# A change to a kernel

A Trainium2 kernel in Tile for eight cores. Each change is traced through the code before it is run; then its result is given, and at the end why.

## The inputs

From the reference program:

~~~python
D_MODEL = 1024
BATCH = 1
SEQ = 512
DEPTH = 1
D_MIX = D_MODEL
HEAD_DIM = 64
RWKV_HEADS = 6
D_RWKV = RWKV_HEADS * HEAD_DIM
DECAY_LORA = 64
AAA_LORA = 64
GATE_LORA = 128
RWKV_LNX_EPS = 64e-5
MOBA_HEADS = 6
D_MOBA = MOBA_HEADS * HEAD_DIM
MOBA_BLOCK = 256
MOBA_TOPK = 3
MOBA_QCHUNK = 32
GMLP_GROUPS = 4
D_GMLP = GMLP_GROUPS * HEAD_DIM
GMLP_CHUNK = 128
D_FF = ((8 * D_MODEL // 3 + 255) // 256) * 256
NORM_EPS = 1e-6
A_COLS = 3 * D_RWKV + DECAY_LORA + AAA_LORA + GATE_LORA
B_COLS = 3 * D_MOBA
C_COLS = 2 * D_GMLP
D_IN = A_COLS + B_COLS + C_COLS
kernel_name = "hymba_rwkv7_moba_gmlp_block"
_first_inputs = setup_float32
_narrow_inputs = setup_float32
~~~

The reference program's inputs, by name, type and shape, before any split over the cores:

~~~text
x: bfloat16 [1, 512, 1024]
pre_mix_g: bfloat16 [1, 1024]
w_in: bfloat16 [1, 1024, 3072]
rwkv_mu: bfloat16 [1, 1408]
rwkv_w0: bfloat16 [1, 384]
rwkv_w2: bfloat16 [1, 64, 384]
rwkv_a0: bfloat16 [1, 384]
rwkv_a2: bfloat16 [1, 64, 384]
rwkv_g2: bfloat16 [1, 128, 384]
rwkv_k_k: bfloat16 [1, 384]
rwkv_k_a: bfloat16 [1, 384]
rwkv_r_k: bfloat16 [1, 6, 64]
rwkv_lnx_g: bfloat16 [1, 384]
rwkv_lnx_b: bfloat16 [1, 384]
gmlp_ln_g: bfloat16 [1, 256]
gmlp_ln_b: bfloat16 [1, 256]
gmlp_w_s: bfloat16 [1, 4, 128, 128]
gmlp_b_s: bfloat16 [1, 4, 128]
w_out: bfloat16 [1, 1024, 1024]
post_mix_g: bfloat16 [1, 1024]
pre_ffn_g: bfloat16 [1, 1024]
w_ffn_in: bfloat16 [1, 1024, 5632]
w_ffn_out: bfloat16 [1, 2816, 1024]
post_ffn_g: bfloat16 [1, 1024]
~~~

## The kernel

This version passes the check below.

~~~python
import math
from contextlib import ExitStack
import concourse.bass as bass
from concourse import mybir
BF = mybir.dt.bfloat16
F32 = mybir.dt.float32
AF = mybir.ActivationFunctionType
OP = mybir.AluOpType
AX = mybir.AxisListType
ALL = [list(range(8))]
def input_shard_spec():
    return {"w_ffn_out": (None, ("core_a", "core_b", "hbm"), None)}
def kernel(tc, ins, outs):
    nc = tc.nc
    V, S, P, T = nc.vector, nc.scalar, nc.gpsimd, nc.tensor
    with (
        ExitStack() as stack,
        tc.sbuf_pool(name="sb", bufs=1) as sb,
        tc.psum_pool(name="pa", bufs=3) as pa,
        tc.psum_pool(name="pb", bufs=2) as pb,
        tc.psum_pool(name="pd", bufs=1) as pd,
        tc.psum_pool(name="pc", bufs=2) as pc,
    ):
        def bank(pool, shape=None, dt=F32):
            return pool.tile(shape or [128, 512], dt, name="bank")
        def tl(name, shape, dt=BF, tag=None):
            return sb.tile(shape, dt, name=name, tag=tag or name)
        x_in = ins["x"][0]
        w_in = ins["w_in"][0]
        xs = [tl(f"x{i}", [128, 1024]) for i in range(4)]
        gcol = tl("gcol8", [8, 128])
        nc.sync.dma_start(out=xs[0][:], in_=x_in[0:128, :])
        nc.scalar.dma_start(out=xs[1][:], in_=x_in[128:256, :])
        nc.sync.dma_start(out=xs[2][:], in_=x_in[256:384, :])
        nc.scalar.dma_start(out=gcol[:], in_=ins["pre_mix_g"].rearrange("l (k p) -> (l k) p", p=128))
        nc.sync.dma_start(out=xs[3][:], in_=x_in[384:512, :])
        ident = tl("ident", [128, 128])
        V.memset(ident[:], 1.0)
        P.affine_select(out=ident[:], in_=ident[:], pattern=[[-1, 128]], compare_op=OP.is_equal, fill=0.0, base=0, channel_multiplier=1)
        mhalf = tl("mhalf", [128, 4], F32)
        V.memset(mhalf[:], -0.5)
        gpat = tl("gpat", [128, 3], F32)
        V.memset(gpat[:], 0.5)
        V.memset(gpat[:, 1:2], 0.0)
        prm = tl("prm", [32, 128])
        V.memset(prm[:], 0.0)
        pidp = nc.gpsimd.partition_id()
        tri = tl("tri", [128, 2, 128])
        V.memset(tri[:], 1.0)
        low = tl("low", [128, 128])
        V.memset(low[:], 1.0)
        blk8 = tl("blk8", [128, 128])
        V.memset(blk8[:], 1.0)
        cbias = tl("cbias", [128, 128])
        V.memset(cbias[:], 0.0)
        hT = tl("hT", [128, 8, 513])
        V.memset(hT[:, :, 0:1], 0.0)
        ones2 = tl("ones2", [128, 2])
        V.memset(ones2[:], 0.0)
        V.memset(ones2[0:64, 0:1], 1.0)
        V.memset(ones2[64:128, 1:2], 1.0)
        ones64 = tl("ones64", [128, 64])
        V.memset(ones64[:], 1.0)
        ones4 = tl("ones4", [4, 128])
        V.memset(ones4[:], 1.0)
        hsel = tl("hsel", [128, 2, 128])
        V.memset(hsel[:], 0.0)
        V.memset(hsel[:, 0, 0:64], 1.0)
        V.memset(hsel[:, 1, 64:128], 1.0)
        L = tl("L", [128, 4, 65], F32)
        lmask = tl("lmask", [128, 4, 65])
        V.memset(lmask[:], 1.0)
        V.memset(lmask[:, :, 0:1], 0.0)
        dz = tl("dz", [128, 4, 65], F32)
        V.memset(dz[:, :, 0:1], 0.0)
        rk_flat = ins["rwkv_r_k"].rearrange("l h d -> l (h d)")
        mu = ins["rwkv_mu"]
        def prow(eng, row, ap):
            n = ap.shape[0]
            eng.dma_start(
                out=prm[row : row + n, :].rearrange("p (a c) -> p a c", a=2),
                in_=ap.unsqueeze(1).broadcast_to([n, 2, 64]),
            )
        prow(nc.sync, 3, mu[:, 1152:1280].rearrange("l (s c) -> (l s) c", s=2))
        wl = tl("wl", [128, 8, 256])
        nc.sync.dma_start(out=wl[:, :, 0:128], in_=w_in[:, 1152:1280].rearrange("(k p) c -> p k c", p=128))
        nc.sync.dma_start(out=prm[5:6, :], in_=mu[:, 1280:1408])
        hsp = bass.ds(nc.gpsimd.snap((pidp % 6) * 64), 64)
        prow(P, 0, mu[:, 0:1152].rearrange("l (s c) -> (l s) c", s=3)[:, hsp])
        prow(P, 8, ins["rwkv_k_k"][:, hsp])
        prow(P, 6, ins["rwkv_w0"][:, hsp])
        prow(P, 7, ins["rwkv_a0"][:, hsp])
        pid = nc.sync.partition_id()
        hd = nc.sync.snap((pid % 6) * 64)
        hs = bass.ds(hd, 64)
        def wcols(name, segs):
            width = sum(n for _, n in segs)
            t = tl(name, [128, 8, width])
            o = 0
            for start, n in segs:
                nc.sync.dma_start(
                    out=t[:, :, o : o + n],
                    in_=w_in[:, bass.ds(start, n)].rearrange("(k p) c -> p k c", p=128),
                )
                o += n
            return t
        w_k = wcols("w_k", [(384 + hd, 64)])
        w_r = wcols("w_r", [(0 + hd, 64)])
        prow(nc.sync, 9, ins["rwkv_k_a"][:, hs])
        prow(nc.sync, 10, rk_flat[:, hs])
        w_v = wcols("w_v", [(768 + hd, 64), (1408 + 768 + hd, 64)])
        wa2 = tl("wa2", [128, 2, 64])
        for e in range(2):
            nc.sync.dma_start(out=wa2[64 * e : 64 * e + 64, 0, :], in_=ins["rwkv_w2"][0][:, hs])
        for e in range(2):
            nc.sync.dma_start(out=wa2[64 * e : 64 * e + 64, 1, :], in_=ins["rwkv_a2"][0][:, hs])
        w_q = wcols("w_q", [(1408 + hd, 64), (1408 + 384 + hd, 64)])
        nc.sync.dma_start(out=wl[:, :, 128:256], in_=w_in[:, 1280:1408].rearrange("(k p) c -> p k c", p=128))
        g2 = tl("g2", [128, 64])
        nc.sync.dma_start(out=g2[:], in_=ins["rwkv_g2"][0][:, hs])
        lng = tl("lng", [128, 2, 64])
        nc.sync.dma_start(out=lng[:, 0, :], in_=ins["rwkv_lnx_g"][:, hs].broadcast_to([128, 64]))
        nc.sync.dma_start(out=lng[:, 1, :], in_=ins["rwkv_lnx_b"][:, hs].broadcast_to([128, 64]))
        wg = tl("wg", [128, 8, 384])
        gm = nc.sync.snap((pid % 2) * 128)
        for o, start in enumerate([gm + 2560, gm + 2816, 2944 - gm]):
            nc.sync.dma_start(out=wg[:, :, 128 * o : 128 * o + 128], in_=w_in[:, bass.ds(start, 128)].rearrange("(k p) c -> p k c", p=128))
        def rsqrt(name, ss, scale, eps, n=1):
            t = tl(name, [128, n], F32)
            V.tensor_scalar(out=t[:], in0=ss, scalar1=scale, scalar2=eps, op0=OP.mult, op1=OP.add)
            r = tl(name + "r", [128, n], F32)
            P.tensor_tensor(out=r[:], in0=t[:], in1=mhalf[:, 0:n], op=OP.pow)
            return r
        gps = bank(pc, [128, 8], BF)
        T.transpose(gps[:], gcol[:], ident[0:8, 0:8])
        gpre = tl("gpre", [128, 8], F32)
        ssx = tl("ssx", [128, 4, 2], F32)
        sq = tl("sqs", [128, 1, 1024])
        rt = tl("rt", [128, 4], F32)
        ri = tl("ri", [128, 4], F32)
        hps = [[bank(pa), bank(pa), bank(pa), bank(pd)], None]
        def h_tile(i):
            if i == 2:
                hps[1] = [bank(pb), bank(pb), bank(pc), bank(pc)]
            dg = tl(f"dg{i}", [128, 128])
            V.tensor_scalar(out=dg[:], in0=ident[:], scalar1=ri[:, i : i + 1], scalar2=32.0, op0=OP.mult, op1=OP.mult)
            for k in range(8):
                o = 256 * (k % 2) + 128 * (i % 2)
                T.matmul(hps[i // 2][k // 2][:, o : o + 128], xs[i][:, 128 * k : 128 * k + 128], dg[:], start=True, stop=True)
        def h_evac(u):
            for j in range(4):
                src = hps[u][j][:].rearrange("p (k t) -> p k t", k=2)
                dst = hT[:, 2 * j : 2 * j + 2, 1 + 256 * u : 257 + 256 * u]
                if j % 2 == 0:
                    V.tensor_tensor(out=dst, in0=src, in1=gpre[:, 2 * j : 2 * j + 2].unsqueeze(2).broadcast_to([128, 2, 256]), op=OP.mult)
                else:
                    for k in range(2):
                        S.activation(out=dst[:, k], in_=src[:, k], func=AF.Copy, scale=gpre[:, 2 * j + k : 2 * j + k + 1])
        def square(i):
            S.activation(out=sq[:, 0, 0:400], in_=xs[i][:, 0:400], func=AF.Square, accum_out=ssx[:, i, 0:1])
            V.tensor_tensor_reduce(out=sq[:, 0, 400:1024], in0=xs[i][:, 400:1024], in1=xs[i][:, 400:1024], scale=1.0, scalar=0.0, op0=OP.mult, op1=OP.add, accum_out=ssx[:, i, 1:2])
        def rinv(i):
            V.tensor_scalar(out=rt[:, i : i + 1], in0=ssx[:, i, 0:1], scalar1=ssx[:, i, 1:2], scalar2=1024e-6, op0=OP.add, op1=OP.add)
            P.tensor_tensor(out=ri[:, i : i + 1], in0=rt[:, i : i + 1], in1=mhalf[:, 0:1], op=OP.pow)
        mgb = tl("mgb", [128, 2, 2, 64])
        mlow = tl("mlow", [128, 2, 64])
        m8 = tl("m8", [128, 64])
        mn8 = tl("mn8", [128, 64])
        i2 = tl("i2", [128, 64])
        with tc.manual_schedule(engines={mybir.EngineType.DVE, mybir.EngineType.Pool}):
            square(0)
            square(1)
            rinv(0)
            square(2)
            rinv(1)
            h_tile(0)
            square(3)
            rinv(2)
            h_tile(1)
            rinv(3)
            h_tile(2)
            V.tensor_copy(out=gpre[:], in_=gps[:])
            h_evac(0)
            h_tile(3)
            h_evac(1)
            P.affine_select(out=tri[:, 0, :], in_=tri[:, 0, :], pattern=[[1, 128]], compare_op=OP.is_gt, fill=0.0, base=0, channel_multiplier=-1)
            P.affine_select(out=tri[:, 1, :], in_=tri[:, 1, :], pattern=[[1, 128]], compare_op=OP.is_ge, fill=0.0, base=0, channel_multiplier=-1)
            P.affine_select(out=low[:], in_=low[:], pattern=[[-1, 128]], compare_op=OP.is_gt, fill=0.0, base=0, channel_multiplier=1)
            b8v = blk8[:].rearrange("p (b j) -> p b j", j=8)
            P.affine_select(out=b8v, in_=b8v, pattern=[[-8, 16], [0, 8]], compare_op=OP.is_ge, fill=0.0, base=0, channel_multiplier=1)
            P.affine_select(out=b8v, in_=b8v, pattern=[[8, 16], [0, 8]], compare_op=OP.is_ge, fill=0.0, base=7, channel_multiplier=-1)
            P.affine_select(out=cbias[:], in_=cbias[:], pattern=[[-1, 128]], compare_op=OP.is_ge, fill=-1e30, base=0, channel_multiplier=1)
            for p in range(2):
                q = slice(64 * p, 64 * p + 64)
                P.tensor_copy(out=mgb[q, 0, :, :], in_=tri[q, :, q])
                P.tensor_copy(out=mgb[q, 1, :, :], in_=tri[q, :, q])
                P.tensor_copy(out=mlow[q, 0, :], in_=low[q, q])
                P.tensor_copy(out=mlow[q, 1, :], in_=low[q, q])
                P.tensor_copy(out=m8[q, :], in_=blk8[q, q])
                P.tensor_copy(out=i2[q, :], in_=ident[q, q])
            P.tensor_scalar(out=mn8[:], in0=m8[:], scalar1=-1.0, scalar2=1.0, op0=OP.mult, op1=OP.add)
        gsel = tl("gsel", [128, 2], F32)
        nc.sync.dma_start(out=gsel[:], in_=gpat[:, bass.ds((pid // 2) % 2, 2)])
        hq = tl("hq", [128, 8, 128])
        nc.sync.dma_start(out=hq[:], in_=hT[:, :, bass.ds((pid // 2) * 128 + 1, 128)])
        wsp = tl("wsp", [128, 2, 128])
        nc.sync.dma_start(out=wsp[:], in_=ins["gmlp_w_s"][0][bass.ds((pid % 2) * 2, 2)].rearrange("g t s -> t g s"))
        gl = tl("gl", [128, 2, 128])
        gm_pool = nc.gpsimd.snap((pidp % 2) * 128)
        gcl = tl("gcl", [128, 1], F32)
        nc.gpsimd.dma_start(out=gcl[:], in_=ins["gmlp_ln_g"][:, bass.ds(gm_pool, 128)].rearrange("l c -> c l"))
        nc.sync.dma_start(out=gl[:, 1, :], in_=ins["gmlp_ln_b"][:, bass.ds(gm, 128)].broadcast_to([128, 128]))
        bsp = tl("bsp", [128, 128])
        for e in range(2):
            nc.sync.dma_start(out=bsp[64 * e : 64 * e + 64, :], in_=ins["gmlp_b_s"][0][bass.ds((pid % 2) * 2 + e, 1)].broadcast_to([64, 128]))
        wo = tl("wo", [128, 8, 1024])
        w_out = ins["w_out"][0]
        nc.sync.dma_start(out=wo[0:64, 0:6, :], in_=w_out[0:384, :].rearrange("(r p) c -> p r c", p=64))
        nc.sync.dma_start(out=wo[64:128, 0:6, :], in_=w_out[384:768, :].rearrange("(r p) c -> p r c", p=64))
        nc.sync.dma_start(out=wo[:, 6:8, :], in_=w_out[768:1024, :].rearrange("(r p) c -> p r c", p=128))
        xo = tl("xo", [128, 2, 256])
        for q in range(4):
            nc.sync.dma_start(
                out=xo[32 * q : 32 * q + 32, :, :],
                in_=x_in.rearrange("(a s) c -> s a c", a=2)[bass.ds(pid * 32, 32), :, 256 * q : 256 * q + 256],
            )
        grow = tl("grow", [4, 3, 256])
        for j, nm in enumerate(["post_mix_g", "pre_ffn_g", "post_ffn_g"]):
            nc.sync.dma_start(out=grow[:, j, :], in_=ins[nm].rearrange("l (q c) -> (l q) c", q=4))
        wf = tl("wf", [128, 8, 2, 352])
        for e in range(2):
            nc.sync.dma_start(
                out=wf[:, :, e, :],
                in_=ins["w_ffn_in"][0][:, bass.ds(2816 * e + pid * 352, 352)].rearrange("(k p) c -> p k c", p=128),
            )
        wd = tl("wd", [128, 3, 1024])
        nc.sync.dma_start(out=wd[:, 0:2, :], in_=ins["w_ffn_out"][0][0:256, :].rearrange("(k p) c -> p k c", p=128))
        nc.sync.dma_start(out=wd[0:96, 2, :], in_=ins["w_ffn_out"][0][256:352, :])
        pps = bank(pc, [128, 32], BF)
        T.transpose(pps[:], prm[:], ident[0:32, 0:32])
        pcol = tl("pcol", [128, 32], F32)
        V.tensor_copy(out=pcol[:], in_=pps[:])
        V.memset(pcol[64:128, 2:3], 0.0)
        omu = tl("omu", [128, 6], F32)
        V.tensor_scalar(out=omu[:], in0=pcol[:, 0:6], scalar1=-1.0, scalar2=1.0, op0=OP.mult, op1=OP.add)
        half = tl("half", [128, 2], F32)
        V.tensor_scalar(out=half[:], in0=pcol[:, 6:8], scalar1=0.5, scalar2=None, op0=OP.mult)
        hka = tl("hka", [128, 2], F32)
        V.tensor_scalar(out=hka[:, 0:1], in0=pcol[:, 9:10], scalar1=0.5, scalar2=None, op0=OP.mult)
        V.tensor_scalar(out=hka[:, 1:2], in0=pcol[:, 9:10], scalar1=-0.5, scalar2=1.0, op0=OP.mult, op1=OP.add)
        k_k = pcol[:, 8:9]
        r_k = pcol[:, 10:11]
        def split_proj(w, cs, row):
            ps = bank(pa)
            for k in range(8):
                for e in range(2):
                    T.matmul(ps[64 * e : 64 * e + 64, 0:257], w[:, k, cs], hT[:, k, 256 * e : 256 * e + 257], start=(k == 0), stop=(k == 7))
            return ps
        def split_shift(ps, row):
            t = tl(f"sp{row}", [128, 256])
            S.activation(out=t[:], in_=ps[:, 1:257], func=AF.Copy, scale=omu[:, row : row + 1])
            o = tl(f"so{row}", [128, 256])
            V.scalar_tensor_tensor(out=o[:], in0=ps[:, 0:256], scalar=pcol[:, row : row + 1], in1=t[:], op0=OP.mult, op1=OP.add)
            return o
        def full_proj(pool, w, cs):
            ps = bank(pool)
            for k in range(8):
                T.matmul(ps[:], w[:, k, cs], hT[:, k, 1:513], start=(k == 0), stop=(k == 7))
            return ps
        def full_shift(ps, row):
            t = tl(f"fp{row}", [128, 512])
            S.activation(out=t[:], in_=ps[:], func=AF.Copy, scale=omu[:, row : row + 1])
            V.scalar_tensor_tensor(out=t[:, 1:512], in0=ps[:, 0:511], scalar=pcol[:, row : row + 1], in1=t[:, 1:512], op0=OP.mult, op1=OP.add)
            return t
        c64 = slice(0, 64)
        wps = split_proj(wl, c64, 3)
        kps = split_proj(w_k, c64, 1)
        wdx = split_shift(wps, 3)
        adp = split_proj(wl, slice(64, 128), 4)
        thw = tl("thw", [128, 256])
        S.activation(out=thw[:], in_=wdx[:], func=AF.Tanh)
        kx = split_shift(kps, 1)
        sqk = tl("sqk", [128, 256])
        S.activation(out=sqk[:], in_=kx[:], func=AF.Square, scale=k_k)
        rps = split_proj(w_r, c64, 0)
        zps = bank(pc, [128, 256])
        for e in range(2):
            q = slice(64 * e, 64 * e + 64)
            T.matmul(zps[q, :], wa2[q, 0, :], thw[q, :], start=True, stop=True)
        adx = split_shift(adp, 4)
        nps = bank(pc, [128, 4])
        for f in range(2):
            T.matmul(nps[:, 2 * f : 2 * f + 2], sqk[:, 128 * f : 128 * f + 128], ones2[:], start=True, stop=True)
        nmx = tl("nmx", [128, 4], F32)
        V.tensor_scalar(out=nmx[:], in0=nps[:], scalar1=1e-24, scalar2=None, op0=OP.max)
        nri = tl("nri", [128, 4], F32)
        P.tensor_tensor(out=nri[:], in0=nmx[:], in1=mhalf[:], op=OP.pow)
        tz = tl("tz", [128, 256], F32)
        S.activation(out=tz[:], in_=zps[:], func=AF.Tanh, scale=0.5, bias=half[:, 0:1])
        hc = -0.5 * math.exp(-0.5)
        V.tensor_scalar(out=dz[:, :, 1:65], in0=tz[:].rearrange("p (c t) -> p c t", c=4), scalar1=hc, scalar2=hc, op0=OP.mult, op1=OP.add)
        V.tensor_tensor_scan(out=L[:].rearrange("p c t -> p (c t)"), data0=lmask[:].rearrange("p c t -> p (c t)"), data1=dz[:].rearrange("p c t -> p (c t)"), initial=0.0, op0=OP.mult, op1=OP.add)
        vps = full_proj(pa, w_v, slice(0, 128))
        rx = split_shift(rps, 0)
        aps = bank(pc, [128, 256])
        for e in range(2):
            q = slice(64 * e, 64 * e + 64)
            T.matmul(aps[q, :], wa2[q, 1, :], adx[q, :], start=True, stop=True)
        ta = tl("ta", [128, 256])
        S.activation(out=ta[:], in_=aps[:], func=AF.Tanh, scale=0.5, bias=half[:, 1:2])
        eL = tl("eL", [128, 4, 65])
        S.activation(out=eL[:], in_=L[:], func=AF.Exp)
        emL = tl("emL", [128, 4, 64])
        S.activation(out=emL[:], in_=L[:, :, 1:65], func=AF.Exp, scale=-1.0)
        ndg = tl("ndg", [128, 4, 128])
        for c in range(4):
            V.tensor_scalar(out=ndg[:, c, :], in0=ident[:], scalar1=nri[:, c : c + 1], scalar2=None, op0=OP.mult)
        rb = bank(pc, [128, 256])
        for f in range(2):
            for e in range(2):
                T.matmul(rb[:, 128 * f : 128 * f + 128], hsel[:, e, :], ndg[:, 2 * f + e, :], start=(e == 0), stop=(e == 1))
        qps = full_proj(pd, w_q, slice(0, 128))
        f1 = tl("f1", [128, 256])
        V.tensor_scalar(out=f1[:], in0=ta[:], scalar1=hka[:, 0:1], scalar2=hka[:, 1:2], op0=OP.mult, op1=OP.add)
        kp = tl("kp", [128, 256])
        V.tensor_tensor(out=kp[:], in0=kx[:], in1=f1[:], op=OP.mult)
        ab = tl("ab", [128, 256])
        V.tensor_scalar(out=ab[:], in0=ta[:], scalar1=0.5, scalar2=0.5, op0=OP.mult, op1=OP.add)
        kkn = tl("kkn", [128, 256])
        V.scalar_tensor_tensor(out=kkn[:], in0=kx[:], scalar=k_k, in1=rb[:], op0=OP.mult, op1=OP.mult)
        bb = tl("bb", [128, 256])
        V.tensor_tensor(out=bb[:], in0=ab[:], in1=kkn[:], op=OP.mult)
        def v4(t):
            return t[:].rearrange("p (c t) -> p c t", c=4)
        XR = tl("XR", [128, 2, 2, 128])
        BT = tl("BT", [128, 2, 128])
        KT = tl("KT", [128, 2, 128])
        def q4(t):
            return t.rearrange("p h (q t) -> p h q t", q=2)
        def e4(t):
            return t.rearrange("p (h q) t -> p h q t", h=2)
        V.tensor_tensor(out=BT[:].rearrange("p h (q t) -> p (h q) t", q=2), in0=v4(bb), in1=emL[:], op=OP.mult)
        V.scalar_tensor_tensor(out=q4(XR[:, :, 0, :]), in0=e4(v4(kkn)), scalar=-1.0, in1=e4(eL[:, :, 0:64]), op0=OP.mult, op1=OP.mult)
        V.tensor_tensor(out=q4(XR[:, :, 1, :]), in0=e4(v4(rx)), in1=e4(eL[:, :, 1:65]), op=OP.mult)
        rcv = [tl(f"rcv{a}", [128, 8, 32]) for a in range(2)]
        gmr = tl("gmr", [128, 8, 32])
        hall = [tl(f"hall{a}", [128, 2, 8, 128]) for a in range(2)]
        fr = [[tl("fr0", [128, 8, 256])], [tl(f"fr1{h}", [128, 8, 128]) for h in range(2)]]
        oall = [tl(f"oall{a}", [128, 8, 256]) for a in range(2)]
        shared = [t[:] for t in rcv + [gmr] + hall + fr[0] + fr[1] + oall]
        cc = stack.enter_context(tc.collective(replica_groups=ALL, shared_outs=shared, sems=14))
        sems = list(cc.sems)
        def send(dst, src, **pat):
            sem = sems.pop()
            cc.remote_dma_broadcast_einops(dst, src, remote_sem=sem, **pat)
            cc.wait_inc(sem, 16, acquire=[dst])
        HP = [slice(0, 64), slice(64, 128)]
        GB = [tl(f"GB{e}", [128, 2, 2, 64]) for e in range(2)]
        GK = [tl(f"GK{e}", [128, 2, 2, 64]) for e in range(2)]
        A = [tl(f"A{e}", [128, 2, 64]) for e in range(2)]
        R = [tl(f"R{e}", [128, 2, 128]) for e in range(2)]
        bktok = tl("bktok", [128, 2, 4, 64])
        vtok = tl("vtok", [128, 4, 129])
        V.memset(vtok[:, :, 128:129], 1.0)
        V.tensor_tensor(out=KT[:].rearrange("p h (q t) -> p (h q) t", q=2), in0=v4(kp), in1=emL[:], op=OP.mult)
        pools = [pa, pb]
        def gram(dst, lt, e):
            ps = bank(pools[e], [128, 2, 2, 64])
            for h in range(2):
                for p in range(2):
                    T.matmul(ps[HP[p], h], lt[HP[e], h, HP[p]], XR[HP[e], h, :, HP[p]], start=True, stop=True)
            V.tensor_tensor(out=dst[e][:], in0=ps[:], in1=mgb[:], op=OP.mult)
        def gram_a(e):
            ps = bank(pools[e], [128, 2, 64])
            for h in range(2):
                for p in range(2):
                    T.matmul(ps[HP[p], h], XR[HP[e], h, 0, HP[p]], BT[HP[e], h, HP[p]], start=True, stop=True)
            V.tensor_tensor(out=A[e][:], in0=ps[:], in1=mlow[:], op=OP.mult)
        def shared_transposes():
            eLC = tl("eLC", [128, 4], F32)
            for e in range(2):
                for p in range(2):
                    S.activation(out=eLC[HP[1 - p], 2 * e : 2 * e + 2], in_=L[HP[e], p::2, 64], func=AF.Exp)
            vx = full_shift(vps, 2)
            vtp = bank(pc, [128, 512], BF)
            for c in range(4):
                T.transpose(vtp[:, 128 * c : 128 * c + 128], vx[:, 128 * c : 128 * c + 128], ident[:])
            S.activation(out=vtok[:, :, 0:128], in_=vtp[:].rearrange("p (c j) -> p c j", c=4), func=AF.Copy)
            tps = bank(pc, [128, 2, 3, 128], BF)
            for f in range(2):
                T.transpose(tps[:, f, 0, :], XR[:, f, 0, :], ident[:])
                T.transpose(tps[:, f, 1, :], BT[:, f, :], ident[:])
                T.transpose(tps[:, f, 2, :], KT[:, f, :], ident[:])
            for e in range(2):
                S.activation(out=R[e][:, :, 64:128], in_=tps[:, :, 0, 64 * e : 64 * e + 64], func=AF.Copy)
            for j in range(2):
                S.activation(
                    out=bktok[:, j].rearrange("p (e h) c -> p h e c", e=2),
                    in_=tps[:, :, 1 + j, :].rearrange("p h (e c) -> p h e c", e=2),
                    func=AF.Copy,
                )
            return eLC
        def keys():
            yield
            gram(GK, KT, 0)
            gram(GK, KT, 1)
            yield
            key_part(0)
            key_part(1)
        def key_part(e):
            r1p = bank(pools[e], [128, 2, 64])
            for h in range(2):
                for p in range(2):
                    T.matmul(r1p[HP[p], h], GK[e][HP[p], h, 0, :], vtok[HP[p], 2 * e + h, 0:64], start=True, stop=True)
            S.activation(out=R[e][:, :, 0:64], in_=r1p[:], func=AF.Copy)
        qk = tl("qk", [64, 2, 512])
        yx = tl("yx", [128, 4, 128])
        def qk_proj():
            S.activation(out=qk[:, 0, :], in_=qps[0:64, :], func=AF.Copy)
            S.activation(out=qk[:, 1, :], in_=qps[64:128, :], func=AF.Copy)
        def moba(a):
            mx = tl(f"mx{a}", [128, 2], F32)
            for j in range(2):
                i = 2 * a + j
                n = 128 * (i + 1)
                ps = bank(pc)
                T.matmul(ps[:, 0:n], qk[:, 0, 128 * i : n], qk[:, 1, 0:n], start=True, stop=False)
                T.matmul(ps[:, 128 * i : n], ident[:], cbias[:], start=False, stop=True)
                V.tensor_reduce(out=mx[:, j : j + 1], in_=ps[:, 0:n], axis=AX.X, op=OP.max)
                if j == 0:
                    yield
            nmax = tl(f"nmax{a}", [128, 2])
            V.tensor_scalar(out=nmax[:], in0=mx[:], scalar1=-1.0, scalar2=None, op0=OP.mult)
            yield
            mt = bank(pc, [2, 128], BF)
            T.transpose(mt[:], nmax[:], ident[:])
            nrow = tl(f"nrow{a}", [2, 2, 128])
            V.tensor_tensor(out=nrow[:], in0=mt[:].unsqueeze(1).broadcast_to([2, 2, 128]), in1=ident[0:2, 0:2].unsqueeze(2).broadcast_to([2, 2, 128]), op=OP.mult)
            nflat = nrow[:].rearrange("p i t -> p (i t)")
            yield
            pts = {}
            for u in range(a + 1):
                ps = bank(pc)
                o = 0
                for b in (2 * u, 2 * u + 1):
                    q0 = max(256 * a, 128 * b)
                    n = 256 * a + 256 - q0
                    T.matmul(ps[:, o : o + n], qk[:, 1, 128 * b : 128 * b + 128], qk[:, 0, q0 : q0 + n], start=True, stop=False)
                    T.matmul(ps[:, o : o + n], ones4[0:2, :], nflat[:, q0 - 256 * a : 256], start=False, stop=(u < a))
                    if u == a:
                        T.matmul(ps[:, o : o + 128], cbias[:], ident[:], start=False, stop=True)
                    pts[b] = (u, o - (q0 - 256 * a))
                    o += n
                pt = tl(f"pt{a}{u}", [128, o])
                S.activation(out=pt[:], in_=ps[:, 0:o], func=AF.Exp, scale=0.125)
                for b in (2 * u, 2 * u + 1):
                    pts[b] = (pt, pts[b][1])
                yield
            mo = bank(pc, [128, 2, 65])
            for j in range(2):
                i = 2 * a + j
                for b in range(i + 1):
                    pt, o = pts[b]
                    T.matmul(mo[:, j, :], pt[:, o + 128 * j : o + 128 * j + 128], vtok[:, b, 64:129], start=(b == 0), stop=(b == i))
            rec = tl(f"rec{a}", [128, 2], F32)
            V.reciprocal(out=rec[:], in_=mo[:, :, 64])
            V.tensor_tensor(out=yx[:, 2 * a : 2 * a + 2, 64:128], in0=mo[:, :, 0:64], in1=rec[:].unsqueeze(2).broadcast_to([128, 2, 64]), op=OP.mult)
            yield
        P.affine_select(out=wsp[:], in_=wsp[:], pattern=[[0, 2], [-1, 128]], compare_op=OP.is_ge, fill=0.0, base=0, channel_multiplier=1)
        snd2 = tl("snd2", [128, 8, 32])
        def gmlp():
            wtp = bank(pd, [128, 2, 128], BF)
            for g in range(2):
                T.transpose(wtp[:, g, :], wsp[:, g, :], ident[:])
            wst = tl("wst", [128, 2, 128])
            S.activation(out=wst[:], in_=wtp[:], func=AF.Copy)
            yield
            gp = bank(pd)
            for e in range(2):
                T.matmul(gp[HP[e], 384:512], gl[:, 1, HP[e]], wst[:, e, :], start=True, stop=True)
            bsb = tl("bsb", [128, 128], F32)
            V.tensor_tensor(out=bsb[:], in0=gp[:, 384:512], in1=bsp[:], op=OP.add)
            for k in range(8):
                T.matmul(gp[:, 0:256], hq[:, k, :], wg[:, k, 128:384], start=(k == 0), stop=(k == 7))
                if k % 2:
                    yield
            for k in range(8):
                T.matmul(gp[:, 256:384], wg[:, k, 0:128], hq[:, k, :], start=(k == 0), stop=(k == 7))
                if k % 4 == 3:
                    yield
            ps = gp[:, 0:384]
            ga = tl("ga", [128, 384], F32)
            S.activation(out=ga[:], in_=ps, func=AF.Square)
            V.tensor_scalar(out=ga[:], in0=ga[:], scalar1=0.044715, scalar2=1.0, op0=OP.mult, op1=OP.add)
            yield
            V.tensor_tensor(out=ga[:], in0=ps, in1=ga[:], op=OP.mult)
            S.activation(out=ga[:], in_=ga[:], func=AF.Tanh, scale=math.sqrt(2.0 / math.pi))
            yield
            go2 = tl("go2", [128, 384], F32)
            V.scalar_tensor_tensor(out=go2[:], in0=ga[:], scalar=1.0, in1=ps, op0=OP.add, op1=OP.mult)
            bst = tl("bst", [128, 6], F32)
            V.bn_stats(out=bst[:], in_=go2[:, 0:256])
            mv = tl("mv", [128, 2], F32)
            V.bn_aggr(out=mv[:], in_=bst[:])
            gr = rsqrt("gr", mv[:, 1:2], 1.0, 4e-6)
            yield
            gvn = tl("gvn", [128, 128])
            V.tensor_scalar(out=gvn[:], in0=go2[:, 0:128], scalar1=mv[:, 0:1], scalar2=gr[:], op0=OP.subtract, op1=OP.mult)
            gu2 = tl("gu2", [128, 2, 128])
            for h in range(2):
                S.activation(out=gu2[:, h], in_=go2[:, 256:384], func=AF.Copy, scale=gsel[:, h : h + 1])
            yield
            for e in range(2):
                T.matmul(gp[HP[e], 384:512], gvn[:, HP[e]], wst[:, e, :], start=True, stop=True)
            spa = tl("spa", [128, 128])
            V.scalar_tensor_tensor(out=spa[:], in0=gp[:, 384:512], scalar=gcl[:], in1=bsb[:], op0=OP.mult, op1=OP.add)
            V.tensor_tensor(out=snd2[:].rearrange("p (h r) t -> p h (r t)", h=2), in0=spa[:].unsqueeze(1).broadcast_to([128, 2, 128]), in1=gu2[:], op=OP.mult)
            yield
        gate = tl("gate", [128, 4, 64])
        G1 = tl("G1", [128, 4, 64])
        G2 = tl("G2", [128, 4, 64])
        def gating():
            ps = bank(pd)
            for k in range(8):
                T.matmul(ps[:], wl[:, k, 128:256], hT[:, k, 1:513], start=(k == 0), stop=(k == 7))
                yield
            l2 = tl("l2", [128, 512])
            l2s = tl("l2s", [128, 512])
            S.activation(out=l2[:], in_=ps[:], func=AF.Copy, scale=omu[:, 5:6])
            S.activation(out=l2s[:, 0:511], in_=ps[:, 0:511], func=AF.Copy, scale=pcol[:, 5:6])
            V.tensor_tensor(out=l2[:, 1:512], in0=l2[:, 1:512], in1=l2s[:, 0:511], op=OP.add)
            tg = tl("tg", [128, 512])
            S.activation(out=tg[:], in_=l2[:], func=AF.Tanh, scale=0.5)
            V.tensor_scalar(out=tg[:], in0=tg[:], scalar1=0.5, scalar2=0.5, op0=OP.mult, op1=OP.add)
            gp = bank(pc, [128, 256])
            for c in range(4):
                T.matmul(gp[:, 64 * c : 64 * c + 64], tg[:, 128 * c : 128 * c + 128], g2[:], start=True, stop=True)
            S.activation(out=gate[:], in_=gp[:].rearrange("p (c i) -> p c i", c=4), func=AF.Copy)
            rkk = tl("rkk", [128, 256])
            P.tensor_tensor(out=rkk[:], in0=rx[:], in1=kp[:], op=OP.mult)
            rk2 = tl("rk2", [128, 2])
            V.tensor_scalar(out=rk2[:], in0=ones2[:], scalar1=r_k, scalar2=None, op0=OP.mult)
            bp = bank(pc, [128, 2, 2])
            for f in range(2):
                T.matmul(bp[:, f, :], rkk[:, 128 * f : 128 * f + 128], rk2[:], start=True, stop=True)
            bon = tl("bon", [128, 4])
            V.tensor_copy(out=bon[:].rearrange("p (e f) -> p f e", e=2), in_=bp[:])
            P.tensor_tensor(out=G1[:], in0=gate[:], in1=lng[:, 0, :].unsqueeze(1).broadcast_to([128, 4, 64]), op=OP.mult)
            P.tensor_tensor(out=G2[:], in0=vtok[:, :, 0:64], in1=bon[:].unsqueeze(2).broadcast_to([128, 4, 64]), op=OP.mult)
            P.tensor_tensor(out=G2[:], in0=G2[:], in1=lng[:, 1, :].unsqueeze(1).broadcast_to([128, 4, 64]), op=OP.add)
            P.tensor_tensor(out=G2[:], in0=G2[:], in1=gate[:], op=OP.mult)
        J32 = tl("J32", [128, 4, 32], F32)
        selq = tl("selq", [4, 4, 32])
        J = J32[:].rearrange("p q t -> p (q t)")
        gains = tl("gains", [128, 3, 256], F32)
        s3 = tl("s3", [128, 2], F32)
        scr = tl("scr", [128, 2, 256])
        x1 = [tl(f"x1{a}", [128, 256], F32) for a in range(2)]
        def tail_constants():
            j32 = tl("j32", [128, 32], F32)
            V.tensor_reduce(out=j32[:], in_=ident[:].rearrange("p (q t) -> p t q", q=4), axis=AX.X, op=OP.add)
            V.tensor_copy(out=J32[:], in_=j32[:].unsqueeze(1).broadcast_to([128, 4, 32]))
            V.tensor_copy(out=selq[:], in_=ident[0:4, 0:4].unsqueeze(2).broadcast_to([4, 4, 32]))
            for a in range(2):
                S.activation(out=scr[:, a, :], in_=xo[:, a, :], func=AF.Square, accum_out=s3[:, a : a + 1])
            for j0, j1 in ((0, 2), (2, 3)):
                yield
                ps = bank(pd)
                n = 256 * (j1 - j0)
                T.matmul(ps[:, 0:n], selq[:].rearrange("p q t -> p (q t)"), grow[:, j0:j1, :].rearrange("p j c -> p (j c)"), start=True, stop=True)
                S.activation(out=gains[:, j0:j1, :].rearrange("p j c -> p (j c)"), in_=ps[:, 0:n], func=AF.Copy)
            yield
        def b2(m):
            return m[:].unsqueeze(1).broadcast_to([128, 2, 64])
        def prod(name, e, l, r, eng, add=None, mask=None, w=64, one=False):
            ps = bank(pools[e], [128, 2, w])
            pe_add = add is not None and eng is S
            for h in range(2):
                for p in range(2):
                    q = HP[p]
                    T.matmul(ps[q, h], l[q, h, :], r[q, h, :], start=True, stop=not pe_add)
                    if pe_add:
                        T.matmul(ps[q, h], ident[q, q], add[q, h, :], start=False, stop=True)
            t = tl(f"{name}{e}", [128, 2, w])
            if one:
                V.tensor_tensor(out=t[:], in0=ps[:], in1=b2(i2), op=OP.add)
            elif mask is not None:
                V.tensor_tensor(out=t[:], in0=ps[:], in1=b2(mask), op=OP.mult)
            elif eng is S:
                S.activation(out=t[:], in_=ps[:], func=AF.Copy)
            elif add is not None:
                V.tensor_tensor(out=t[:], in0=ps[:], in1=add[:], op=OP.add)
            else:
                V.tensor_copy(out=t[:], in_=ps[:])
            return t
        def plus_one(name, e, m):
            t = tl(f"{name}{e}", [128, 2, 64])
            P.tensor_tensor(out=t[:], in0=m[:], in1=b2(i2), op=OP.add)
            return t
        def solve_low(e):
            Ae = A[e][:]
            ATe = GB[e][:, :, 0, :]
            A8 = tl(f"A8{e}", [128, 2, 64])
            A8T = tl(f"A8T{e}", [128, 2, 64])
            V.tensor_tensor(out=A8[:], in0=Ae, in1=b2(m8), op=OP.mult)
            V.tensor_tensor(out=A8T[:], in0=ATe, in1=b2(m8), op=OP.mult)
            A2 = prod("A2", e, A8T, A8, S)
            A2T = prod("A2T", e, A8, A8T, V)
            IA8 = tl(f"IA8{e}", [128, 2, 64])
            IA8T = tl(f"IA8T{e}", [128, 2, 64])
            V.tensor_tensor(out=IA8T[:], in0=A8T[:], in1=b2(i2), op=OP.add)
            V.tensor_tensor(out=IA8[:], in0=A8[:], in1=b2(i2), op=OP.add)
            yield
            W = prod("W", e, IA8T, A2, S, add=IA8)
            A4T = prod("A4T", e, A2, A2T, V)
            WT = prod("WT", e, A2, IA8T, V, add=IA8T)
            yield
            return prod("DT", e, W, A4T, V, add=WT)
        def solve_high(e, DT):
            Ae = A[e][:]
            N1T = prod("N1T", e, Ae, DT, V, mask=mn8)
            v0 = prod("v0", e, DT, R[e], S, w=128)
            yield
            N1 = prod("N1", e, DT, Ae, V, mask=mn8)
            I1T = plus_one("I1T", e, N1T)
            yield
            N2T = prod("N2T", e, N1, N1T, V)
            v1 = prod("v1", e, I1T, v0, S, w=128)
            yield
            I2T = plus_one("I2T", e, N2T)
            N2 = prod("N2", e, N1T, N1, S)
            yield
            I4T = prod("I4T", e, N2, N2T, V, one=True)
            v2 = prod("v2", e, I2T, v1, S, w=128)
            yield
            UQ_[e] = prod("UQ", e, I4T, v2, S, w=128)
        UQ_ = [None, None]
        st = [None]
        RQs = [None, None]
        def states(e):
            U = UQ[e]
            mn = bank(pools[e], [128, 2, 64])
            nn = bank(pools[e], [128, 2, 64])
            for h in range(2):
                tt = 2 * e + h
                for p in range(2):
                    q = HP[p]
                    o = nn[HP[1 - p], h]
                    T.matmul(o, bktok[q, 0, tt, :], U[q, h, 0:64], start=True, stop=False)
                    T.matmul(o, bktok[q, 1, tt, :], vtok[q, tt, 0:64], start=False, stop=True)
                    o = mn[q, h]
                    T.matmul(o, U[q, h, 64:128], bktok[q, 0, tt, :], start=True, stop=True)
            M = tl(f"M{e}", [128, 2, 64])
            V.tensor_tensor(out=M[:], in0=mn[:], in1=b2(i2), op=OP.add)
            D = tl(f"D{e}", [128, 2, 64], F32)
            for h in range(2):
                S.activation(out=D[:, h], in_=nn[:, h], func=AF.Copy, scale=eLC[:, 2 * e + h : 2 * e + h + 1])
            rq = bank(pools[e], [128, 2, 64])
            for h in range(2):
                for p in range(2):
                    q = HP[p]
                    T.matmul(rq[q, h], U[q, h, 64:128], GB[e][q, h, 1, :], start=True, stop=False)
                    T.matmul(rq[q, h], ident[:, HP[e]], XR[:, h, 1, q], start=False, stop=True)
            RQ = tl(f"RQ{e}", [128, 2, 64])
            S.activation(out=RQ[:], in_=rq[:], func=AF.Copy)
            RQs[e] = RQ
            yield
            for h in range(2):
                for p in range(2):
                    c = 4 * e + 2 * h + p
                    if c == 7:
                        break
                    q, qn = HP[p], HP[1 - p]
                    sn = tl(f"st{c + 1}", [128, 64])
                    if c == 0:
                        V.tensor_copy(out=sn[qn], in_=D[qn, h])
                    else:
                        ps = bank(pools[e], [128, 64])
                        T.matmul(ps[qn], M[q, h], st[c][q], start=True, stop=True)
                        V.scalar_tensor_tensor(out=sn[qn], in0=ps[qn], scalar=eLC[qn, 2 * e + h : 2 * e + h + 1], in1=D[qn, h], op0=OP.mult, op1=OP.add)
                    st.append(sn)
                    yield
        snd = [tl(f"snd{a}", [128, 8, 32]) for a in range(2)]
        def outputs(e):
            U, RQ = UQ[e], RQs[e]
            y = bank(pools[e], [128, 2, 64])
            for h in range(2):
                for p in range(2):
                    c, q, o = 4 * e + 2 * h + p, HP[p], y[HP[p], h]
                    T.matmul(o, GB[e][q, h, 1, :], U[q, h, 0:64], start=True, stop=False)
                    T.matmul(o, GK[e][q, h, 1, :], vtok[q, 2 * e + h, 0:64], start=False, stop=(c == 0))
                    if c:
                        T.matmul(o, RQ[q, h], st[c][q], start=False, stop=True)
            bst = tl(f"ybst{e}", [128, 2, 6], F32)
            mv = tl(f"ymv{e}", [128, 2, 2], F32)
            for h in range(2):
                V.bn_stats(out=bst[:, h], in_=y[:, h])
            for h in range(2):
                V.bn_aggr(out=mv[:, h], in_=bst[:, h])
            yr = rsqrt(f"yrs{e}", mv[:, :, 1], 1.0, 64e-5, 2)
            yield
            yc = tl(f"yc{e}", [128, 2, 64])
            for h in range(2):
                V.tensor_scalar(out=yc[:, h], in0=y[:, h], scalar1=mv[:, h, 0:1], scalar2=yr[:, h : h + 1], op0=OP.subtract, op1=OP.mult)
            V.tensor_tensor(out=yc[:], in0=yc[:], in1=G1[:, 2 * e : 2 * e + 2], op=OP.mult)
            V.tensor_tensor(out=yx[:, 2 * e : 2 * e + 2, 0:64], in0=yc[:], in1=G2[:, 2 * e : 2 * e + 2], op=OP.add)
            yield
        def exchange(e):
            yt = bank(pools[e], [128, 2, 128], BF)
            for h in range(2):
                T.transpose(yt[:, h], yx[:, 2 * e + h, :], ident[:])
            S.activation(out=snd[e][:].rearrange("p r t -> p (r t)"), in_=yt[:].rearrange("p h t -> p (h t)"), func=AF.Copy)
            send(rcv[e][:], snd[e][:], rearrange="R p S f -> S p R f")
        def post(a):
            mix = bank(pools[a], [128, 256])
            slots = [(rcv[a][:, k, :], k) for k in range(6)] + [(gmr[:, 4 * a + j, :], 6 + j % 2) for j in range(4)]
            for j, (lhs, k) in enumerate(slots):
                for q in range(4):
                    T.matmul(mix[32 * q : 32 * q + 32, :], lhs, wo[:, k, 256 * q : 256 * q + 256], start=(j == 0), stop=(j == 9), tile_position=(0, 32 * q))
                if j in (5, 9):
                    yield
            sa = tl(f"sa{a}", [128, 4], F32)
            mg = tl(f"mg{a}", [128, 256], F32)
            V.tensor_tensor(out=mg[:], in0=mix[:], in1=gains[:, 0, :], op=OP.mult)
            S.activation(out=scr[:, a, :], in_=mix[:], func=AF.Square, accum_out=sa[:, 0:1])
            sc2 = tl(f"sc2{a}", [128, 256])
            V.tensor_tensor_reduce(out=sc2[:], in0=mg[:], in1=xo[:, a, :], scale=2.0, scalar=0.0, op0=OP.mult, op1=OP.add, accum_out=sa[:, 1:2])
            S.activation(out=scr[:, a, :], in_=mg[:], func=AF.Square, accum_out=sa[:, 2:3])
            V.tensor_copy(out=sa[:, 3:4], in_=s3[:, a : a + 1])
            yield
            ps = bank(pools[a], [128, 4])
            T.matmul(ps[:], J, sa[:], start=True, stop=True)
            ss = tl(f"ss{a}", [128, 4], F32)
            V.tensor_copy(out=ss[:], in_=ps[:])
            rm = rsqrt(f"rm{a}", ss[:, 0:1], 1.0 / 1024, 1e-6)
            yield
            t1 = tl(f"t1{a}", [128, 1], F32)
            V.scalar_tensor_tensor(out=t1[:], in0=ss[:, 2:3], scalar=rm[:], in1=ss[:, 1:2], op0=OP.mult, op1=OP.add)
            t2 = tl(f"t2{a}", [128, 1], F32)
            V.scalar_tensor_tensor(out=t2[:], in0=t1[:], scalar=rm[:], in1=ss[:, 3:4], op0=OP.mult, op1=OP.add)
            r2 = rsqrt(f"r2{a}", t2[:], 1.0 / 1024, 1e-6)
            yield
            h2 = tl(f"h2{a}", [128, 256])
            V.scalar_tensor_tensor(out=x1[a][:], in0=mg[:], scalar=rm[:], in1=xo[:, a, :], op0=OP.mult, op1=OP.add)
            V.tensor_tensor(out=h2[:], in0=x1[a][:], in1=gains[:, 1, :], op=OP.mult)
            yield
            dg2 = tl(f"dg2{a}", [128, 128])
            V.tensor_scalar(out=dg2[:], in0=ident[:], scalar1=r2[:], scalar2=None, op0=OP.mult)
            hp2 = bank(pools[a], [128, 2, 4, 32])
            for b in range(2):
                T.matmul(hp2[:, b].rearrange("p q t -> p (q t)"), h2[:, 128 * b : 128 * b + 128], dg2[:], start=True, stop=True)
            yield
            hsn = tl(f"hsn{a}", [128, 2, 128])
            for b in range(2):
                src = hp2[:, b].rearrange("p q t -> p (q t)")
                if b:
                    V.tensor_copy(out=hsn[:, b], in_=src)
                else:
                    S.activation(out=hsn[:, b], in_=src, func=AF.Copy)
                send(hall[a][:, b], hsn[:, b], repeat="R p c -> S p R c")
            yield
        ov = outs[0][0].rearrange("(a r t) c -> a t r c", r=8, a=2)
        acts = [None, None]
        obs = [None, None]
        def ffn_in(a):
            act = acts[a] = tl(f"act{a}", [128, 3, 256])
            for m in range(3):
                n = 128 if m < 2 else 96
                ps = bank(pa, [128, 2, 256])
                for e in range(2):
                    for j in range(8):
                        b, q = j // 4, j % 4
                        T.matmul(ps[0:n, e, :], wf[:, 2 * q + b, e, 128 * m : 128 * m + n], hall[a][:, b, :, 32 * q : 32 * q + 32], start=(j == 0), stop=(j == 7))
                    yield
                sg = tl(f"sg{a}{m}", [128, 256])
                S.activation(out=sg[0:n], in_=ps[0:n, 0, :], func=AF.Silu)
                V.tensor_tensor(out=act[0:n, m, :], in0=sg[0:n], in1=ps[0:n, 1, :], op=OP.mult)
                yield
        def ffn_out(a):
            act = acts[a]
            fs = tl(f"fs{a}", [128, 8, 256])
            banks = [bank(pool, [128, 2, 256]) for pool in (pc, pc, pa, pa)]
            for s, ms in ((0, (0, 1)), (0, (2,)), (1, (0, 1, 2))):
                for s2, ps in enumerate(banks):
                    tok = 32 * (2 * s2 + s)
                    for m in ms:
                        n = 128 if m < 2 else 96
                        for q in range(4):
                            T.matmul(ps[32 * q : 32 * q + 32, s, :], act[0:n, m, tok : tok + 32], wd[0:n, m, 256 * q : 256 * q + 256], start=(m == 0), stop=(m == 2), tile_position=(0, 32 * q))
                    if s:
                        if s2 % 2:
                            V.tensor_copy(out=fs[:, 2 * s2 : 2 * s2 + 2, :], in_=ps[:])
                        else:
                            S.activation(out=fs[:, 2 * s2 : 2 * s2 + 2, :], in_=ps[:], func=AF.Copy)
            send(fr[a][0][:], fs[:], rearrange="R p S f -> S p R f")
        def ffn_out_halves(a):
            act = acts[a]
            for hc, pools_ in enumerate(((pc, pc, pa, pa), (pd, pb, pb, pa))):
                fs = tl(f"fs{a}{hc}", [128, 8, 128])
                banks = [bank(pool, [128, 2, 128]) for pool in pools_]
                steps = ((0, (0, 1)), (0, (2,)), (1, (0, 1, 2))) if hc == 0 else ((0, (0, 1, 2)), (1, (0, 1, 2)))
                for s, ms in steps:
                    for s2, ps in enumerate(banks):
                        tok = 32 * (2 * s2 + s)
                        for m in ms:
                            n = 128 if m < 2 else 96
                            for q in range(4):
                                c0 = 256 * q + 128 * hc
                                T.matmul(ps[32 * q : 32 * q + 32, s, :], act[0:n, m, tok : tok + 32], wd[0:n, m, c0 : c0 + 128], start=(m == 0), stop=(m == 2), tile_position=(0, 32 * q))
                        if s:
                            if s2 % 2:
                                V.tensor_copy(out=fs[:, 2 * s2 : 2 * s2 + 2, :], in_=ps[:])
                            else:
                                S.activation(out=fs[:, 2 * s2 : 2 * s2 + 2, :], in_=ps[:], func=AF.Copy)
                send(fr[a][hc][:], fs[:], rearrange="R p S f -> S p R f")
        def final(a):
            fp = bank(pb, [128, 256])
            n = 256 // len(fr[a])
            for h, part in enumerate(fr[a]):
                for r in range(8):
                    T.matmul(fp[:, n * h : n * h + n], ident[:], part[:, r, :], start=(r == 0), stop=(r == 7))
            sf = tl(f"sf{a}", [128, 1], F32)
            S.activation(out=scr[:, a, :], in_=fp[:], func=AF.Square, accum_out=sf[:])
            fg = tl(f"fg{a}", [128, 256], F32)
            V.tensor_tensor(out=fg[:], in0=fp[:], in1=gains[:, 2, :], op=OP.mult)
            yield
            ps = bank(pb, [128, 1])
            T.matmul(ps[:], J, sf[:], start=True, stop=True)
            rf = rsqrt(f"rf{a}", ps[:], 1.0 / 1024, 1e-6)
            ob = tl(f"ob{a}", [128, 256])
            V.scalar_tensor_tensor(out=ob[:], in0=fg[:], scalar=rf[:], in1=x1[a][:], op0=OP.mult, op1=OP.add)
            obs[a] = ob
            yield
        def gather(a):
            for h in range(2):
                p = slice(64 * h, 64 * h + 64)
                send(oall[a][p], obs[a][p], repeat="R p c -> S p R c")
                for q in (2 * h, 2 * h + 1):
                    eng = nc.scalar if a and q % 2 else nc.sync
                    eng.dma_start(out=ov[a, :, :, 256 * q : 256 * q + 256], in_=oall[a][32 * q : 32 * q + 32, :, :])
        def together(*gens):
            live, done = list(enumerate(gens)), {}
            while live:
                for k, g in list(live):
                    try:
                        next(g)
                    except StopIteration as r:
                        done[k] = r.value
                        live.remove((k, g))
            return [done[k] for k in range(len(gens))]
        for e in range(2):
            gram_a(e)
            gram(GB, BT, e)
        wbank = []
        def go(order):
            for name in order.replace(" ", ""):
                if name == "#":
                    if not wbank:
                        wbank.append(bank(pd, [128, 256]))
                    T.matmul(wbank[0][:], ident[:], xs[0][:, 0:256], start=True, stop=True)
                else:
                    next(G[name], None)
        gd = gating()
        G = dict(x=moba(0), m=gmlp(), c=tail_constants())
        def some(name, n):
            for _ in range(n):
                yield next(G[name], None)
        def fill():
            yield from gd
            yield from some("m", 8)
        eLC = shared_transposes()
        DT = together(solve_low(0), solve_low(1), keys())
        qk_proj()
        together(solve_high(0, DT[0]), solve_high(1, DT[1]), fill())
        UQ = UQ_
        E = mybir.EngineType
        stack.enter_context(tc.manual_schedule(engines={E.PE, E.Activation, E.DVE, E.Pool}))
        G.update(s=states(0), t=states(1), o=outputs(0), p=outputs(1), y=moba(1), u=post(0), v=post(1), f=ffn_in(0), h=ffn_in(1), j=final(0), k=final(1))
        go("s s m s x s x o s x x m o m x")
        exchange(0)
        go("m")
        send(gmr[:], snd2[:], rearrange="R p S f -> S p R f")
        go("t c c y y t c u y u t u y u t p y u u #### u p y u")
        exchange(1)
        S.activation(out=scr[:, 0, 0:1], in_=s3[:, 0:1], func=AF.Silu)
        go("###### f vv v ff f v f v f f v f v f v")
        ffn_out(0)
        go("h h h h j h h j h h h")
        gather(0)
        ffn_out_halves(1)
        go("k k")
        gather(1)
~~~

## The check

Each version is built for the chip and then run in the instruction-level simulator with its race detector on. The run must end, and the outputs must be finite and agree with the reference within bounds. A version can fail by a data race, a semaphore race, a deadlock, NaN or inf, wrong values, a read of memory that it has not written, or a refusal by the build. The simulator fills memory that was never written with NaN and refuses most reads of bytes that still belong to an earlier tile. Tile gives a tile its slot at its first write; tiles of one tag take their slots in the order in which the code first writes them, while other ready work may be reordered; a deadlock over slots is found when the kernel is built.

## Change 1, to the kernel above

~~~diff
--- before.py
+++ after.py
@@ -880,13 +880,13 @@
         exchange(0)
         go("m")
         send(gmr[:], snd2[:], rearrange="R p S f -> S p R f")
-        go("t c c y y t c u y u t u y u t p y u u #### u p y u")
+        go("t u c c y u y t y u u t u y u t p u #### y y u p u")
         exchange(1)
         S.activation(out=scr[:, 0, 0:1], in_=s3[:, 0:1], func=AF.Silu)
         go("###### f vv v ff f v f v f f v f v f v")
         ffn_out(0)
-        go("h h h h j h h j h h h")
+        go("h h h h h h j h j h h")
+        ffn_out_halves(1)
         gather(0)
-        ffn_out_halves(1)
         go("k k")
         gather(1)
~~~

### Trace

1. Inventory.
   - Hunk 1 replaces one `go` string. It touches the generators `t` (states(1), pool pb), `u` (post(0), pool pa), `c` (tail_constants, pool pd, tiles `J32`, `selq`, `s3`, `gains`), `y` (moba(1), pool pc), `p` (outputs(1), pb) and the `#` filler (pd).
   - Hunk 2, first line, moves the `j` trips (final(0), pb, `fr[0]`, `gains`, `x1[0]`) later among the `h` trips (ffn_in(1), pa).
   - Hunk 2, second part, puts `ffn_out_halves(1)` (pc, pa, pd, pb, `fr[1]`) before `gather(0)` (`oall[0]`). This also changes which `sems.pop()` each gets.

2. Trips of `t`: four before, four after. states(1) yields after `RQs[e] = RQ`, then after c=4, 5 and 6, and c=7 breaks. `st` therefore holds entries up to st7 at the fourth `t`. The first `p` follows that `t`, so `st[c]` for c=4..7 exists.

3. Trips of `y`: six before, six after. moba(1) yields at j==0, nmax, nrow, u=0, u=1 and the end: six. The sixth writes `yx[:, 2:4, 64:128]`. Both late `y` come before `exchange(1)`, and the second `p`, which writes `yx[:, 2:4, 0:64]`, does too. The transposes in `exchange(1)` have every byte.

4. Trips of `u`: seven before, nine after. The ninth meets `next(G[name], None)` and returns None. The eighth, with the two `send(hall[0]...)` calls, falls after `####`, still before any `f`.

5. Does the early first `u` deadlock? It makes PE read `rcv[0]`; the second reads `gmr`. `exchange(0)` and the gmr send are written earlier on every core, and their sources need no later work. `mix` sits in pa (three slots), while states(1) and outputs(1) use pb and moba pc. No slot cycle appears.

6. Does post(0) read constants before they are written? The third `u` reads `gains[:, 0, :]` and `s3`; the fourth reads `J`; the sixth reads `gains[:, 1, :]`. Both `c` trips come after the first `u` and before the second, so those depend on what two trips cover.

7. Trips of `c`: the old string "t c c y y t c u ..." has three; the new "t u c c y u y t y u u ..." has two. By hand:
   - Trip 1 runs J32, selq and both `s3` columns, enters the loop with (0, 2) and stops at the `yield` that heads the body.
   - Trip 2 does the matmul for columns 0 to 512, writes `gains[:, 0:2, :]`, enters (2, 3) and stops at the same `yield`.
   - Trip 3 would write `gains[:, 2:3, :]`.

   So step 6 closes for indices 0 and 1, and index 2 remains.

8. Does some other string supply trip 3? "s s m s x s x o s x x m o m x", "m", "###### f vv v ff ...", the `h`/`j` string and "k k" hold no `c`. `fill()` draws from `gd` and `some("m", 8)` only. `G.update` does not rebind `c`, and nothing drains it.

9. Is index 2 read? final(a) runs `V.tensor_tensor(out=fg[:], in0=fp[:], in1=gains[:, 2, :], op=OP.mult)` on the first `j` and the first `k`. `gains` has its own tag in a bufs=1 pool, and its only writer is the `S.activation(out=gains[:, j0:j1, :]...` line. Columns 512 to 767 of each partition are never written on any core, and DVE reads them on every schedule. The product then goes through `ob` to the output.

10. Remaining part of hunk 2. The `h` trips number nine in both strings (six, one, two), matching 3 × (2+1) yields, and `acts[1]` is complete before `ffn_out_halves(1)`. Two `j` trips set `obs[0]` before `gather(0)`. Total sends are 2+1+4+1+2+4 = 14, matching `sems=14`, and every core pops in the same order. pd is held by `wbank`, whose last matmul precedes the halves. final(0)'s pb banks are evacuated by the second `j`, before the halves take two pb banks.

11. Weighing. The reordering of `u`, `y`, `j` and the halves closes. The dropped third `c` is certain: final(0) reads `gains[:, 2, :]` unwritten. In a simulator that fills such memory with NaN, the same fault could be reported as NaN in `fg`, but its first event is the unwritten read. The forecast is a failure as a read of memory never written, with NaN the nearest alternative label.

Verdict before the run: it reads memory that it has not written, or goes out of bounds (chance of passing: 3 in 100).

### Result

The version read memory that it had not written, or went out of bounds.

~~~text
concourse.bass_interp.WorkerFailure: Worker process crashed during simulation: 2 (exit code 1), 3 (exit code 1), 4 (exit code 1), 7 (exit code 1), 8 (exit code 1)
Worker 2 raised RuntimeError: Attempt to read data for sbuf tensor gains_542 (id: 118) accessed memory that's uninitialized
(The other workers' errors are in this exception's `raised`, and on stderr.)
~~~

## Trying a fix

Steps 7 to 9 found this fault: the message's `gains_542` is `gains`, whose columns 512 to 767 lack their third `c`. The printed crash list names workers 2, 3, 4, 7 and 8. A repair must supply that trip before `####`, where `wbank` takes the single pd slot.

~~~diff
--- before.py
+++ after.py
@@ -881,5 +881,5 @@
         go("m")
         send(gmr[:], snd2[:], rearrange="R p S f -> S p R f")
-        go("t u c c y u y t y u u t u y u t p u #### y y u p u")
+        go("t u c c y u y t c y u u t u y u t p u #### y y u p u")
         exchange(1)
         S.activation(out=scr[:, 0, 0:1], in_=s3[:, 0:1], func=AF.Silu)
~~~

With three `c` trips, `gains[:, 2:3, :]` is written before any `j` or `k`. The added trip needs one pd bank: the earlier one is evacuated by Activation, and `wbank` is first written later, so no slot cycle forms. `grow` and `selq` are ready by then. The ninth `u` stays an empty step. The main risk is a fault in the moved `ffn_out_halves(1)` that the early crash hid; its 14 sends and its bank counts still close. Chance of passing: 93 in 100.

The patched version passed the check.

The pass confirms that the third `c` was all that was missing; it proves neither hunk alone, and the patched version was not run on a chip. The patch cures the fault and gives up nothing of the change but the dropping of the third `c`. The 14 sends named before the run are those of the whole kernel; `ffn_out_halves(1)` makes two of them. The cause's "must supply that trip before `####`" is too strict: by the code, a `c` after the last `#` of "###### f vv v ...", still before the first `j`, would also do, since `wbank` is then finished.

## Why change 1 failed

The rule comes from the check: a version can fail by a read of memory that it has not written. Before the change, the third `c` of "t c c y y t c u ..." wrote the `post_ffn_g` row in `gains[:, 2, :]`, by which final(a) multiplies. On a chip (not run) the multiplication would take whatever SBUF held there, so the output would be wrong: by the code this is harm.

The trace in hindsight. The forecast was right. Step 7 decided it by running the generator to each `yield`, and step 8 shut out another source of the third trip. The result settles step 11's doubt between a refused read and NaN: the read was refused. The patched version keeps the moved `u`, `y` and `j` trips and the early `ffn_out_halves(1)`, and it passed, which agrees with steps 2 to 5 and 10 in the simulator. No second fault showed.

To carry over. When a change rewrites a string that steps generators, count each letter in all strings against the generator's yields, and check which writes lie behind each trip that was dropped.
